# A change to a kernel

A Trainium2 kernel in raw Bass. Each change is traced through the code before it is run; then its result is given, and at the end why.

## The inputs

From the reference program:

~~~python
D_MODEL = 1024
BATCH = 1
SEQ = 512
DEPTH = 1
GDN_HEADS = 8
GDN_HEAD_DIM = 128
GDN_WIDTH = GDN_HEADS * GDN_HEAD_DIM
CONV_WIDTH = 4
GDN_CHUNK = 64
FOX_HEADS = 16
FOX_HEAD_DIM = 64
FOX_WIDTH = FOX_HEADS * FOX_HEAD_DIM
FOX_BLOCK = 128
D_FF = -(-8 * D_MODEL // (3 * 256)) * 256
EPS = 1e-6
IN_SPLITS = (
    GDN_WIDTH, GDN_WIDTH, GDN_WIDTH,
    GDN_WIDTH,
    GDN_HEADS, GDN_HEADS,
    FOX_WIDTH, FOX_WIDTH, FOX_WIDTH,
    FOX_HEADS,
    FOX_WIDTH,
    D_MODEL, D_MODEL,
)
D_IN = sum(IN_SPLITS)
kernel_name = "hybrid_gdn_fox_gated_merge"
_drawn_inputs = setup_inputs
def setup_inputs(seed: int = 0) -> dict:
    key = jax.random.key(seed)
    ks = jax.random.split(key, 20)
    f32 = jnp.float32
    def dense(k, fan_in, fan_out):
        return jax.random.normal(k, (DEPTH, fan_in, fan_out), f32) * fan_in ** -0.5
    def gain(k, n):
        return 1.0 + 0.02 * jax.random.normal(k, (DEPTH, n), f32)
    x = jax.random.normal(ks[0], (BATCH, SEQ, D_MODEL), f32)
    dt = jnp.exp(jax.random.uniform(ks[5], (DEPTH, GDN_HEADS), f32,
                                    minval=np.log(1e-3), maxval=np.log(1e-1)))
    return {
        "x": x,
        "norm_mix_w": gain(ks[1], D_MODEL),
        "w_in": dense(ks[2], D_MODEL, D_IN),
        "conv_w": jax.random.normal(ks[3], (DEPTH, CONV_WIDTH, 3 * GDN_WIDTH), f32) * CONV_WIDTH ** -0.5,
        "a_log": jnp.log(jax.random.uniform(ks[4], (DEPTH, GDN_HEADS), f32, minval=1.0, maxval=16.0)),
        "dt_bias": dt + jnp.log(-jnp.expm1(-dt)),
        "gdn_norm_w": gain(ks[6], GDN_HEAD_DIM),
        "fox_f_bias": jax.random.uniform(ks[7], (DEPTH, FOX_HEADS), f32, minval=1.0, maxval=4.0),
        "w_branch_a": dense(ks[8], GDN_WIDTH, D_MODEL),
        "w_branch_b": dense(ks[9], FOX_WIDTH, D_MODEL),
        "w_out": dense(ks[10], D_MODEL, D_MODEL),
        "norm_ffn_w": gain(ks[11], D_MODEL),
        "w_gate": dense(ks[12], D_MODEL, D_FF),
        "w_up": dense(ks[13], D_MODEL, D_FF),
        "w_down": dense(ks[14], D_FF, D_MODEL),
        "norm_final_w": 1.0 + 0.02 * jax.random.normal(ks[15], (D_MODEL,), f32),
    }
def setup_inputs(seed=0):
    import zlib
    import numpy as np
    out = dict(_drawn_inputs(seed))
    spreads = {}
    factors = {'norm_mix_w': 4.354, 'gdn_norm_w': 8.0, 'norm_ffn_w': 13.378, 'norm_final_w': 8.189}
    for name, (base, spread) in spreads.items():
        noise = np.random.default_rng([zlib.crc32(name.encode()), seed]).standard_normal(out[name].shape)
        drawn = base * np.exp(spread * noise) if base else spread * noise
        out[name] = __import__('jax').numpy.asarray(drawn.astype(out[name].dtype))
    for name, factor in factors.items():
        out[name] = (out[name] * factor).astype(out[name].dtype)
    return out
~~~

## The kernel

This version passes the check below. Parts that the changes do not touch are left out, as marked.

~~~python
from contextlib import ExitStack
import concourse.bass as bass
from concourse import mybir
ALU = mybir.AluOpType
ACT = mybir.ActivationFunctionType
AX = mybir.AxisListType
F32 = mybir.dt.float32
F32R = mybir.dt.float32r
BF16 = mybir.dt.bfloat16
P = 128
EPS = 1e-6
NEG = -1e30
def hybrid_block(nc, x, norm_mix_w, w_in, conv_w, a_log, dt_bias, gdn_norm_w, fox_f_bias, w_branch_a,
                 w_branch_b, w_out, norm_ffn_w, w_gate, w_up, w_down, norm_final_w, out):
    _, T, D = x.shape
# ... lines 16 to 18 left out
    FD = D // FH
    TAPS = conv_w.shape[1]
    F = w_gate.shape[2]
    C = P
    TT, KT, FT = T // P, D // P, F // P
    NCONV = 3 * H
# ... lines 25 to 31 left out
    UNIT = KT * P
    QKV0 = 0
# ... lines 34 to 37 left out
    FFN0 = OUT0 + KT // 4
    DOWN0 = FFN0 + 2 * FT // 4
    NMIX, NFFN, GNW = TAPS * NCONV, TAPS * NCONV + KT, TAPS * NCONV + 2 * KT
# ... lines 41 to 47 left out
    LINE = 32
    BS = 16
    NB = P // BS
    with ExitStack() as ctx:
        def sem(name):
            return ctx.enter_context(nc.semaphore(name))
        def keep(name, shape, dt=F32):
            return ctx.enter_context(nc.sbuf_tensor(name, shape, dt))
        h_hi = keep("h_hi", [P, KT, T], F32R)
        h_lo = keep("h_lo", [P, KT, T], F32R)
        raw = keep("raw", [P, 4, UNIT])
        w_hi = keep("w_hi", [P, 2, UNIT], F32R)
        w_lo = keep("w_lo", [P, 2, UNIT], F32R)
        mixT = keep("mixT", [P, KT, T])
        ident = keep("ident", [P, P])
        step = keep("step", [P, 7 * P])
        after = keep("after", [P, P])
# ... lines 65 to 67 left out
        eye = keep("eye", [P, LINE])
# ... lines 69 to 72 left out
        prm = keep("prm", [P, P])
        gate = keep("gate", [P, 2, T])
        tmp = keep("tmp", [P, 2, T])
        ss = keep("ss", [P, LINE])
        ms_half = keep("ms_half", [P, LINE])
        ms = keep("ms", [P, LINE])
        rstd = keep("rstd", [P, LINE])
        with ExitStack() as part:
# ... lines 81 to 90 stand in the diff
            pad_gdn = sb("pad_gdn", [P, LINE])
            qkv = sb("qkv", [P, NCONV, T])
            o = sb("o", [P, H, C])
            Tm = sb("Tm", [P, H, C])
            Zm = sb("Zm", [P, H, C])
# ... lines 96 to 102 left out
            Kd = sb("Kd", [P, H, C])
# ... lines 104 to 116 left out
            sp = sb("sp", [P, TT, 3 * H])
# ... lines 118 to 133 left out
            c1 = sb("c1", [P, H])
            oss = sb("oss", [P, H])
            osc = sb("osc", [P, H])
            cv = tmp
# ... lines 138 to 144 stand in the diff
            pad_fox = sb("pad_fox", [P, 13 * LINE])
            vT = sb("vT", [P, T])
            v2 = sb("v2", [P, TT, 2, P], F32R)
            q2 = sb("q2", [P, 2, T], F32R)
            k2 = sb("k2", [P, 2, T], F32R)
            kl2 = sb("kl2", [P, 2, T], F32R)
            zt = sb("zt", [P, T])
            NS = TT * (TT + 1) // 2 * P
            with ExitStack() as exact:
                probs = exact.enter_context(nc.sbuf_tensor("probs", [P, 2 * NS], F32))
# ... lines 155 to 167 left out
            def sb(name, shape, dt=F32):
                return part.enter_context(nc.sbuf_tensor(name, shape, dt))
# ... lines 170 to 173 left out
        with ExitStack() as part:
            def sb(name, shape, dt=F32):
                return part.enter_context(nc.sbuf_tensor(name, shape, dt))
# ... lines 177 to 179 left out
            x2T = sb("x2T", [P, KT, T])
# ... lines 181 to 184 left out
        ps = ctx.enter_context(nc.psum_tensor("ps", [P, 8, 512], F32))
        x_loaded = [sem(f"x_loaded{t}") for t in range(TT)]
        prm_loaded = sem("prm_loaded")
        small_loaded = sem("small_loaded")
        w_loaded = [sem(f"w_loaded{s}") for s in range(4)]
        w_high = sem("w_high")
        w_low = sem("w_low")
        unit_done = sem("unit_done")
        consts_ready = sem("consts_ready")
        prm_turned = sem("prm_turned")
        prm_ready = sem("prm_ready")
        sq_summed = sem("sq_summed")
# ... lines 197 to 209 stand in the diff
        gate_sums = sem("gate_sums")
        gexp_ready = sem("gexp_ready")
        cum_taken = sem("cum_taken")
        cum_stored = sem("cum_stored")
# ... lines 214 to 235 left out
        eye_ready = sem("eye_ready")
# ... lines 237 to 318 left out
        x2_copied = sem("x2_copied")
        x2_turned = sem("x2_turned")
        diag_ready = sem("diag_ready")
        wide_done = sem("wide_done")
        wide_ready = sem("wide_ready")
# ... lines 324 to 366 left out
        for bank, some in ((4, (1, 2, 3, 4, 5, 6, 7, 8, 10)), (5, (9, 11, 12, 13, 14)), (0, (15,))):
            col = 0
            for row in some:
                ROW_AT[row] = ps[:, bank, col:col + H * (row + 1)].rearrange("p (h n) -> p h n", h=H)
                col += H * (row + 1)
            assert col <= 512
        QUADS = [slice(q, q + 2 * BS) for q in range(0, P, 2 * BS)]
        TASKS = [(h, b) for h in range(2) for b in range(TT)]
        START = [h * NS + b * (b + 1) // 2 * P for h, b in TASKS]
# ... lines 376 to 390 stand in the diff
                if not first:
                    sp.wait_ge(w_low, 4 * q + r - 3)
                sp.dma_start(raw[:, r, :].rearrange("p (k n) -> p k n", n=src.shape[2]), src)\
                    .then_inc(w_loaded[r], 16)
            load(0, 0, col_tile(w_in, 0), True)
# ... lines 396 to 405 stand in the diff
            with sp.Fori(1, NCONV // 4) as i:
                for r in range(4):
                    load(i, r, col_tile(w_in, i * (4 * P) + r * P))
            with sp.Fori(0, TT // 2) as i:
                for n in range(2 * FILL):
                    c2, u = divmod(n, FILL)
                    load(i * 3 + (GATE0 + n // 4), n % 4,
                         col_tile(w_in, i * (4 * P) + (GATES[u // 2] + (2 * c2 + u % 2) * P)))
# ... lines 414 to 416 left out
            for s in range(2):
                sp.wait_ge(gate_stored[s], 16 * (3 * KT // 2) + LEAD[gate_stored[s]])
# ... lines 419 to 424 left out
            def load_gates(i):
                for r in range(2):
                    sp.wait_ge(y_sum, led(y_sum, i * 2 + r - 1))
# ... lines 428 to 460 left out
        def _(pool):
            pool.memset(ident[:, :], 0.0).then_inc(consts_ready, 1)
            pool.memset(step[:, :], 1.0).then_inc(consts_ready, 1)
            pool.memset(after[:, :], 1.0).then_inc(consts_ready, 1)
            pool.memset(low[:, :], 1.0).then_inc(consts_ready, 1)
            pool.memset(tri_neg[:, :], -1.0).then_inc(consts_ready, 1)
            pool.memset(blk_neg[:, :], -1.0).then_inc(consts_ready, 1)
            pool.memset(ident_b[:, :], 0.0).then_inc(consts_ready, 1)
            pool.memset(mask_b[:, :], 0.0).then_inc(consts_ready, 1)
            pool.memset(half_neg[:, :], -0.5).then_inc(consts_ready, 1)
            pool.memset(own_neg[:, 0:NB], -1.0).then_inc(consts_ready, 1)
            pool.wait_ge(consts_ready, 10)
# ... lines 473 to 475 left out
            select(ident[:, :], [[-1, P]], 0, 1, ALU.not_equal, 1.0).then_inc(consts_ready, 1)
            def power(dst, src, n):
                return pool.tensor_tensor(dst, src, half_neg[:, 0:n], ALU.pow)
            def low_part(q, r):
                pool.wait_ge(w_high, 4 * q + r + 1)
                pool.tensor_tensor(w_lo[:, r % 2, :], raw[:, r, :], w_hi[:, r % 2, :], ALU.subtract)\
                    .then_inc(w_low, 1)
            def units(first, n):
# ... lines 484 to 494 stand in the diff
            tri = tri_neg[:, :].rearrange("p (b j) -> p b j", j=BS)
# ... lines 496 to 504 stand in the diff
            select(v, [[-2 * BS, P // (2 * BS)], [0, BS]], 0, 1, ALU.is_ge, 0.0).then_inc(consts_ready, 1)
            pool.wait_ge(consts_ready, 19)
            select(v, [[2 * BS, P // (2 * BS)], [0, BS]], BS - 1, -1, ALU.is_ge, 0.0).then_inc(consts_ready, 1)
# ... lines 508 to 516 stand in the diff
                if n < TT * FILL + AHEAD:
                    low_part(GATE0 + (n + 2) // 4, (n + 2) % 4)
            def decay_rows(c):
                if c > 0:
                    pool.wait_ge(L_ready, 2 * c)
                    pool.wait_ge(qk_ready, 2 * c)
                for rows, half_g in ((gm_hi, g_hi), (gm_lo, g_lo)):
                    pool.tensor_tensor(rows[:, :, :], after[:, :].unsqueeze(1).broadcast_to([P, H, C]),
# ... lines 525 to 533 left out
            for c in range(TT):
                n = c * FILL + AHEAD
                pool.wait_ge(k_sums, c + 1)
                power(rn[:, H:2 * H], nsum[:, H:2 * H], H).then_inc(rk_ready, 1)
# ... lines 538 to 574 left out
            pool.wait_ge(ms_ready, TT + 1)
            power(rstd[:, 0:TT], ms[:, 0:TT], TT).then_inc(rstd_ready, 1)
# ... lines 577 to 581 left out
            for t in range(TT):
                pool.wait_ge(ms_ready, TT + 1 + t + 1)
                power(rstd[:, t:t + 1], ms[:, t:t + 1], 1).then_inc(rstd_ready, 1)
        @block.scalar
        def _(act):
            def high_part(q, r, first=False):
                act.wait_ge(w_loaded[r], 16 * q + 16)
                if not first:
                    act.wait_ge(unit_done, 4 * q + r - 1)
# ... lines 591 to 629 stand in the diff
                    act.activation(gb[:, :, :], gb[:, :, :], ACT.Exp, scale=-1.0).then_inc(gate_exp, 1)
                    act.activation(alog[:, :], alog[:, :], ACT.Exp).then_inc(gate_exp, 1)
                    act.wait_ge(gate_exp, 2)
                    act.activation(gabs[:, :, :], gabs[:, :, :], ACT.Ln, bias=1.0).then_inc(gate_exp, 1)
            for r in range(4):
                conv(2, r)
                if r == 0:
                    act.wait_ge(gate_sums, 2)
                    act.activation(cum[:, :], ps[0:FH, 6, :], ACT.Copy).then_inc(cum_taken, 1)
# ... lines 639 to 646 left out
            act.wait_ge(conv_out, NCONV)
# ... lines 648 to 669 left out
            def chunk(c):
# ... lines 671 to 686 left out
                for b in range(NB // 2, NB):
                    act.activation(Zm[:, :, b * BS:(b + 1) * BS], Wb[:, :, :], ACT.Copy,
                                   scale=own_neg[:, b:b + 1]).then_inc(Z_right, 1)
# ... lines 690 to 709 left out
                for h in range(H if c > 0 else 0):
                    act.wait_ge(qs_done, c * 2 - 2 + h // 4 + 1)
                    act.activation(o[:, h, :], bank4(4 + h // 4)[:, h % 4, :], ACT.Copy,
                                   scale=gexp[:, 0, c * H + h:c * H + h + 1]).then_inc(qs_ready, 1)
# ... lines 714 to 725 left out
            def fox(i, products, attention):
# ... lines 727 to 752 left out
                if products:
                    high_ahead(q, 1)
                    act.wait_ge(unit_done, 4 * q + 2)
                    for h in range(2):
                        act.activation(q2[0:FD, h, :], ps[h * FD:(h + 1) * FD, 1, :], ACT.Copy,
                                       scale=FD ** -0.5).then_inc(q_taken, 1)
# ... lines 759 to 819 left out
            def half_squares(a):
                act.wait_ge(x2_turned, 4 * a + 4)
                for t in range(TT):
                    act.activation(gin[:, t // 2, t % 2, :], ps[:, 4 + t, :], ACT.Square,
                                   accum_out=ss[:, a * TT + t:a * TT + t + 1]).then_inc(sq_summed, 1)
            for j in range(KT):
                high_ahead(OUT0 + j // 4, j % 4)
                act.wait_ge(unit_done, OUT0 * 4 + j + 1)
                act.activation(h_hi[:, j, :], ps[:, j % 4, :], ACT.Copy,
                               scale=prm[:, NFFN + j:NFFN + j + 1]).then_inc(h_high, 1)
# ... lines 830 to 832 left out
            def silu(i, k):
                act.wait_ge(ffn_scaled, led(ffn_scaled, i * 2 + k + 1))
                act.activation(gate[:, k, :], gate[:, k, :], ACT.Silu).then_inc(ffn_gate, 1)
            def f_high(i, k):
                act.wait_ge(ffn_mul, led(ffn_mul, i * 2 + k + 1))
                act.activation(f_hi[:, bass.ds(i * 2 + k, 1), :], tmp[:, k:k + 1, :], ACT.Copy)\
                    .then_inc(ffn_high, 1)
# ... lines 840 to 846 stand in the diff
                    f_high(i - 1, 1)
                high_ahead(i + FFN0, 1)
                high_ahead(i + FFN0, 2)
                silu(i, 1)
                f_high(i, 0)
                high_ahead(i + FFN0, 3)
# ... lines 853 to 859 left out
            for t in range(TT):
                act.wait_ge(down_done, t + 1)
                act.activation(raw[:, t, :], ps[:, 2 * t:2 * t + 2, :].rearrange("p b n -> p (b n)"),
                               ACT.Square, accum_out=ss[:, 2 * TT + t:2 * TT + t + 1]).then_inc(sq_summed, 1)
        @block.vector
        def _(dve):
            def copy(dst, src):
                return dve.tensor_copy(dst, src)
            def split(hi, lo, src, high, low_, n):
# ... lines 869 to 906 stand in the diff
                        dve.wait_ge(conv_tap, q * 12 + 3 * r + n - 1)
                    dve.scalar_tensor_tensor(
                        out=cv[:, r % 2, n:T], in0=ps[:, r, 0:T - n],
                        scalar=prm[:, bass.ds(q * 4 + ((TAPS - 1 - n) * NCONV + r), 1)],
# ... lines 911 to 927 stand in the diff
                    dve.scalar_tensor_tensor(out=gv[:, :, H:3 * H], in0=sums[:, :, 2 * H:32], scalar=-1.0,
                                             in1=bias_ff[:, :].unsqueeze(1).broadcast_to([P, TT, FH]),
                                             op0=ALU.mult, op1=ALU.subtract).then_inc(small_taken, 1)
                    copy(gb[:, :, :], sums[:, :, H:2 * H]).then_inc(small_taken, 1)
                if r == 2:
                    dve.wait_ge(gate_exp, 5)
                    dve.scalar_tensor_tensor(out=sp[:, :, :], in0=gv[:, :, :], scalar=0.0, in1=gabs[:, :, :],
                                             op0=ALU.max, op1=ALU.add).then_inc(gate_step, 1)
                    dve.tensor_scalar(gb[:, :, :], gb[:, :, :], 1.0, None, ALU.add).then_inc(gate_step, 1)
# ... lines 937 to 944 left out
                    copy(g_hi[:, :], g[:, :]).then_inc(g_split, 1)
# ... lines 946 to 948 left out
                    dve.wait_ge(consts_ready, 22)
                    copy(upto[:, :], step[:, 3 * P:4 * P]).then_inc(g_split, 1)
# ... lines 951 to 967 left out
            def chunk(c):
# ... lines 969 to 1023 left out
                for row in range(1, BS):
                    at = step0 + 2 * (row - 1)
# ... lines 1026 to 1167 left out
            def first_pair():
# ... lines 1169 to 1180 left out
                dve.tensor_tensor(v2[:, :, :, FD:P], ps[:, 5, :].rearrange("p (t h n) -> p t h n", t=TT, h=2),
                                  v2[:, :, :, 0:FD].bitcast(F32), ALU.subtract).then_inc(v_ready, 1)
                for h in range(2):
                    dve.wait_ge(k_taken, 2 * h + 2)
                    for v in range(2):
                        dve.tensor_tensor(kl2[v * FD:(v + 1) * FD, h, :], ps[h * FD:(h + 1) * FD, 2, :],
                                          k2[0:FD, h, :].bitcast(F32), ALU.subtract).then_inc(k_ready, 1)
# ... lines 1188 to 1195 left out
            for j in range(KT):
                quad, r = j // 4, j % 4
                dve.wait_ge(ab_gate, j + 1)
                for k in range(2):
                    dve.wait_ge(unit_done, (2 * quad + k + AB0) * 4 + r + 1)
                    dve.tensor_tensor(gin[:, j % 2, k, :], gin[:, j % 2, k, :], ps[:, 4 * k + r, :], ALU.mult)\
                        .then_inc(ab_mul, 1)
                dve.wait_ge(y_low, led(y_low, j - 1))
                dve.wait_ge(ab_mul, led(ab_mul, 2 * j + 2))
                dve.tensor_tensor(tmp[:, j % 2, :], gin[:, j % 2, 0, :], gin[:, j % 2, 1, :], ALU.add)\
# ... lines 1206 to 1212 stand in the diff
            dve.wait_ge(ms_halved, 1)
            dve.wait_ge(sq_summed, 3 * TT)
# ... lines 1215 to 1225 stand in the diff
                                  f_hi[:, bass.ds(i * 2 + k, 1), :].bitcast(F32), ALU.subtract)\
                    .then_inc(ffn_low, 1)
            def ffn_pair(i, k, first=False):
                j = i * 2 + k
                dve.wait_ge(unit_done, (i + FFN0) * 4 + 2 * k + 1)
                dve.tensor_tensor(gate[:, k, :], ps[:, 2 * k, :], rstdb[:, :], ALU.mult)\
# ... lines 1232 to 1236 left out
                dve.wait_ge(unit_done, (i + FFN0) * 4 + 2 * k + 2)
# ... lines 1238 to 1242 left out
                dve.tensor_tensor(tmp[:, k, :], tmp[:, k, :], gate[:, k, :], ALU.mult).then_inc(ffn_mul, 1)
# ... lines 1244 to 1250 left out
            for t in range(TT + 1):
                if t < TT:
                    dve.wait_ge(sq_summed, 3 * TT + t + 1)
                    mean_square(t, 2 * TT + t)
                if t > 0:
                    dve.wait_ge(rstd_ready, TT + 1 + t)
                    dve.scalar_tensor_tensor(
                        out=x_res[:, t - 1, :], in0=ps[:, 2 * t - 2:2 * t, :].rearrange("p b n -> p (b n)"),
                        scalar=rstd[:, t - 1:t], in1=wfin, op0=ALU.mult, op1=ALU.mult)\
                        .then_inc(fin_ready, 1)
        @block.tensor
        def _(pe):
            def turn(dst, src):
# ... lines 1264 to 1274 stand in the diff
            def product(bank, wts, acts, n):
                wl, xl, k = PASSES[n]
                return pe.matmul(ps[:, bank, :], wts[wl][k], acts[xl][:, k, :], start=(n == 0),
                                 stop=(n == len(PASSES) - 1))
            def slot(r):
                return [[half_w[:, r % 2, k * P:(k + 1) * P] for k in range(KT)] for half_w in (w_hi, w_lo)]
            def unit(q, r, hi, lo, tasks=(), last_input=None, at=None, bank=0):
                pe.wait_ge(w_low, 4 * q + r + 1)
                tasks = list(tasks)
                every = max(1, len(PASSES) // max(1, len(tasks)))
                for n in range(len(PASSES)):
                    if last_input and n == len(PASSES) - 3:
                        pe.wait_ge(*last_input)
                    if tasks and (n in at if at else n % every == every - 1):
                        tasks.pop(0)()
                    last = product(bank + r, slot(r), (hi, lo), n)
                last.then_inc(unit_done, 1)
                for task in tasks:
                    task()
            pe.wait_ge(consts_ready, 11)
# ... lines 1295 to 1303 stand in the diff
                    order += [3 * k, 3 * k + 1] if k < KT else []
                    order += [3 * (k - lag) + 2] if k >= lag else []
                pe.wait_ge(w_high, r + 1)
# ... lines 1307 to 1330 stand in the diff
                        last = turn(ps[:, 5, t * 64:(t + 1) * 64], smT[:, t * P:(t + 1) * P])
                    last.then_inc(small_back, 1)
            def conv_gates():
                pe.wait_ge(consts_ready, 22)
                pe.wait_ge(gate_step, 4)
                for n, lhs in enumerate((step[:, 3 * P:4 * P], after[:, :], step[:, 4 * P:5 * P])):
                    last = pe.matmul(ps[:, 5, n * TT * H:(n + 1) * TT * H], lhs, g[:, :], start=True, stop=True)
                last.then_inc(gate_sums, 1)
                for t in range(TT):
# ... lines 1340 to 1347 stand in the diff
                for r in range(4):
                    conv(i, r)
            pe.wait_ge(cum_taken, 1)
            def mm(dst, lhs, rhs):
                return pe.matmul(dst, lhs, rhs, start=True, stop=True)
            def decay(c):
                pe.wait_ge(gm_ready, 2 * c + 2)
                for a in range(2):
                    for rows in (gm_hi, gm_lo):
                        last = pe.matmul(ps[:, a, :], upto[:, :], half(rows, a).rearrange("p h c -> p (h c)"),
                                         start=(rows is gm_hi), stop=(rows is gm_lo))
                    last.then_inc(D_done, 1)
            at = [0]
            def fill(m):
                for _ in range(m):
# ... lines 1363 to 1367 left out
                    last = product(6 + n % 2, slot(r), (h_hi, h_lo), k)
                    if k == len(PASSES) - 1:
                        last.then_inc(unit_done, 1)
                    at[0] += 1
            def chunk(c):
# ... lines 1373 to 1379 left out
                def per_head(a, do, sem_):
                    for h in range(4):
                        last = do(h, 4 * a + h)
# ... lines 1383 to 1424 left out
                def pair(r, do, sem_):
                    left, right = PAIRS[r]
                    for m in range(H):
                        last = do(m, left, right)
# ... lines 1429 to 1484 left out
            def o_turns(c, bank=2):
                pe.wait_ge(of_ready, led(of_ready, c + 1))
                for a in range(2):
                    for h in range(4):
                        last = turn(bank4(bank + a)[:, h, :], ofn[:, 4 * a + h, :])
# ... lines 1490 to 1498 left out
            def fox(i, products, attention):
# ... lines 1500 to 1519 left out
                def probs_turn(h):
                    def go():
# ... lines 1522 to 1526 left out
                        for bank, parts in TURNED:
                            for k, col in parts:
                                for b in range(k, TT):
                                    s = START[h * TT + b] + k * P
                                    last = turn(ps[:, bank, col + (b - k) * P:col + (b - k + 1) * P], probs[:, s:s + P])
                            last.then_inc(probs_turned, 1)
                    return go
                def values(h):
                    def go():
# ... lines 1536 to 1538 left out
                        for k in range(TT):
                            s, n = h * NS + KSTART[k], (TT - k) * P
                            for at, half_p in enumerate((pT_hi, pT_lo)):
                                last = pe.matmul(ps[:, 7 - h, k * P:T], v2[:, k, h, :], half_p[:, s:s + n],
# ... lines 1543 to 1545 left out
                def v_turn():
                    pe.wait_ge(v_taken, i + 1)
                    for b in range(TT):
                        last = turn(ps[:, 5, b * P:(b + 1) * P], vT[:, b * P:(b + 1) * P])
# ... lines 1550 to 1587 left out
            def x2_turn(j):
                def go():
                    pe.wait_ge(x2_copied, j + 1)
                    if j == 4:
                        pe.wait_ge(sq_summed, 2 * TT)
                    for t in range(TT):
                        last = turn(ps[:, 4 + t, j % 4 * P:(j % 4 + 1) * P], x2T[:, j, t * P:(t + 1) * P])
                    last.then_inc(x2_turned, 1)
                return go
            pe.wait_ge(ab_mul, led(ab_mul, 2 * KT - 2))
# ... lines 1598 to 1609 stand in the diff
                for r in range(4):
                    if not first:
# ... lines 1612 to 1620 stand in the diff
                ffn(i)
            def down(k):
                q, r = DOWN0 + k // 4, k % 4
                pe.wait_ge(w_low, 4 * q + r + 1)
                passes = ((f_hi, w_hi), (f_hi, w_lo), (f_lo, w_hi))
# ... lines 1626 to 1629 left out
                for at, (t, n, p) in enumerate(order):
# ... lines 1631 to 1633 left out
                    last = pe.matmul(ps[:, 2 * t + n, :], xt[:, k, t * P:(t + 1) * P],
                                     wt[:, r % 2, n * 512:n * 512 + 512], start=(k == 0 and p == 0),
                                     stop=(k == FT - 1 and p == 2))
                    if k == FT - 1 and (n, p) == (1, 2):
                        last.then_inc(down_done, 1)
# ... lines 1639 to 1652 left out
def kernel(**inputs):
# ... lines 1654 to 1663 left out
    shape = arrays["in_x"].shape
# ... lines 1665 to 1668 left out
~~~

## The check

Each version is built for the chip and then run in the instruction-level simulator with its race detector on. The run must end, and the outputs must be finite and agree with the reference within bounds. A version can fail by a data race, a semaphore race, a deadlock, NaN or inf, wrong values, a read of memory that it has not written, or a refusal by the build. The simulator fills memory that was never written with NaN and refuses most reads of bytes that still belong to an earlier tile.

## Change 1, to the kernel above

~~~diff
--- before.py
+++ after.py
@@ -81,10 +81,14 @@
             def sb(name, shape, dt=F32):
                 return part.enter_context(nc.sbuf_tensor(name, shape, dt))
             x_nat = sb("x_nat", [P, TT, D])
-            xn = sb("xn", [P, TT, D])
             prm_rows = sb("prm_rows", [P, P])
             wsm = sb("wsm", [P, KT, 32])
             wsm_both = sb("wsm_both", [P, KT, 64], F32R)
+            row_rstd = sb("row_rstd", [P, T])
+            hs = sb("hs", [P, 3, T])
+            pad_raw = sb("pad_raw", [P, 170 * LINE])
+            hr_hi = sb("hr_hi", [P, KT, T], F32R)
+            hr_lo = sb("hr_lo", [P, KT, T], F32R)
         with ExitStack() as part:
             def sb(name, shape, dt=F32):
                 return part.enter_context(nc.sbuf_tensor(name, shape, dt))
@@ -138,7 +142,7 @@
             X = Yn
             w = Tm
             sums = Lc[:, :, :].rearrange("p h s -> p (h s)").rearrange("p (t n) -> p t n", t=TT)
-            smT = Kd[0:64, 0:4, :].rearrange("p a n -> p (a n)")
+            smT = gate[0:64, 0, :]
         with ExitStack() as part:
             def sb(name, shape, dt=F32):
                 return part.enter_context(nc.sbuf_tensor(name, shape, dt))
@@ -197,13 +201,13 @@
         ms_ready = sem("ms_ready")
         ms_halved = sem("ms_halved")
         rstd_ready = sem("rstd_ready")
-        x_scaled = sem("x_scaled")
+        conv_scaled = sem("conv_scaled")
+        hs_ready = sem("hs_ready")
+        hs_scaled = sem("hs_scaled")
         x_turned = sem("x_turned")
         h_high = sem("h_high")
         h_low = sem("h_low")
         wsm_high = sem("wsm_high")
-        wsm_ready = sem("wsm_ready")
-        small_summed = sem("small_summed")
         small_taken = sem("small_taken")
         gate_exp = sem("gate_exp")
         gate_step = sem("gate_step")
@@ -376,15 +380,12 @@
         TURNED = ((4, ((0, 0),)), (5, ((1, 0),)), (6, ((2, 0), (3, 2 * P))))
         COLS = [(0, 4 * P), (4 * P, 7 * P), (7 * P, 10 * P)]
         KSTART = [0, 4 * P, 7 * P, 9 * P]
+        NORMED = ((0,), (1, 2), (3,), (4,), (5,), (6,), (7,), ())
         @block.sync
         def _(sp):
             x_tiles = x[0].rearrange("(t p) d -> p t d", p=P)
             for t in range(TT):
                 sp.dma_start(x_nat[:, t, :], x_tiles[:, t, :]).then_inc(x_loaded[t], 16)
-            for row, src in ((0, conv_w[0].rearrange("w (n p) -> (w n) p", p=P)),
-                             (NMIX, norm_mix_w[0].rearrange("(n p) -> n p", p=P)),
-                             (NFFN, norm_ffn_w[0].rearrange("(n p) -> n p", p=P)), (GNW, gdn_norm_w)):
-                sp.dma_start(prm_rows[row:row + src.shape[0], :], src).then_inc(prm_loaded, 16)
             def col_tile(wt, col):
                 return wt[0].rearrange("(k p) n -> p k n", p=P)[:, :, bass.ds(col, P)]
             def load(q, r, src, first=False):
@@ -396,10 +397,10 @@
             for s, n in LEAD.items():
                 sp.sem_inc(s, n)
             w_cols = w_in[0].rearrange("(k p) n -> p k n", p=P)
+            for r in range(1, 4):
+                load(0, r, col_tile(w_in, r * P), True)
             sp.dma_start(wsm[:, :, 0:2 * H], w_cols[:, :, GA:GA + 2 * H]).then_inc(small_loaded, 16)
             sp.dma_start(wsm[:, :, 2 * H:32], w_cols[:, :, FF:FF + FH]).then_inc(small_loaded, 16)
-            for r in range(1, 4):
-                load(0, r, col_tile(w_in, r * P), True)
             sp.dma_start(bias_dt[:, :], dt_bias[0].partition_broadcast(P)).then_inc(small_loaded, 16)
             sp.dma_start(bias_ff[:, :], fox_f_bias[0].partition_broadcast(P)).then_inc(small_loaded, 16)
             sp.dma_start(alog[:, :], a_log[0].partition_broadcast(P)).then_inc(small_loaded, 16)
@@ -484,11 +485,6 @@
                 with pool.Fori(0, n) as i:
                     for r in range(4):
                         low_part(i + first, r)
-            def row_power(t):
-                pool.wait_ge(ms_ready, t + 1)
-                power(rstd[:, t:t + 1], ms[:, t:t + 1], 1).then_inc(rstd_ready, 1)
-            row_power(0)
-            row_power(1)
             select(step[:, :], [[1, 7 * P]], -3 * P, -1, ALU.is_ge, 0.0).then_inc(consts_ready, 1)
             select(after[:, :], [[-1, P]], 0, 1, ALU.is_gt, 0.0).then_inc(consts_ready, 1)
             select(low[:, :], [[-1, P]], 0, 1, ALU.is_ge, 0.0).then_inc(consts_ready, 1)
@@ -496,9 +492,6 @@
             select(tri, [[-BS, NB], [-1, BS]], 0, 1, ALU.is_gt, 0.0).then_inc(consts_ready, 1)
             pool.wait_ge(consts_ready, 15)
             select(tri, [[BS, NB], [0, BS]], BS - 1, -1, ALU.is_ge, 0.0).then_inc(consts_ready, 1)
-            row_power(2)
-            row_power(3)
-            low_part(QKV0, 0)
             select(ident_b[:, :], [[-1, P]], 0, 1, ALU.not_equal, 1.0).then_inc(consts_ready, 1)
             select(mask_b[:, :], [[-1, P]], 0, 1, ALU.is_ge, NEG).then_inc(consts_ready, 1)
             v = blk_neg[:, :].rearrange("p (r s) -> p r s", s=BS)
@@ -508,9 +501,22 @@
             select(own_neg[:, 0:NB], [[-BS, NB]], 0, 1, ALU.is_ge, 0.0).then_inc(consts_ready, 1)
             pool.wait_ge(consts_ready, 21)
             select(own_neg[:, 0:NB], [[BS, NB]], BS - 1, -1, ALU.is_ge, 0.0).then_inc(consts_ready, 1)
-            for r in range(1, 4):
-                low_part(QKV0, r)
-            units(QKV0 + 1, NCONV // 4 - 1)
+            def raw_sum(k):
+                if k >= 3:
+                    pool.wait_ge(h_low, KT + k - 2)
+                pool.wait_ge(h_low, k + 1)
+                pool.tensor_tensor(hs[:, k % 3, :], hr_hi[:, k, :].bitcast(F32), hr_lo[:, k, :].bitcast(F32), ALU.add)\
+                    .then_inc(hs_ready, 1)
+            low_part(QKV0, 0)
+            low_part(QKV0, 1)
+            pool.wait_ge(ms_ready, TT)
+            power(rstd[:, 0:TT], ms[:, 0:TT], TT).then_inc(rstd_ready, TT)
+            for r in range(2, 8):
+                low_part(QKV0 + r // 4, r % 4)
+                raw_sum(r - 2)
+            raw_sum(6)
+            raw_sum(7)
+            units(QKV0 + 2, NCONV // 4 - 2)
             low_part(GATE0, 0)
             low_part(GATE0, 1)
             def ahead(n):
@@ -591,39 +597,55 @@
                 act.activation(w_hi[:, r % 2, :], raw[:, r, :], ACT.Copy).then_inc(w_high, 1)
             def high_ahead(q, r):
                 high_part(q if r < 2 else q + 1, (r + 2) % 4)
-            def norm_high(col):
-                for k in range(KT):
-                    act.wait_ge(x_turned, k + 1)
-                    act.activation(h_hi[:, k, :], ps[:, k, :], ACT.Copy,
-                                   scale=prm[:, col + k:col + k + 1]).then_inc(h_high, 1)
-            for t in range(TT):
+            def square(t):
                 act.wait_ge(x_loaded[t], 16)
-                act.activation(xn[:, t, :], x_nat[:, t, :], ACT.Square,
+                if t > 0:
+                    act.wait_ge(sq_summed, t)
+                act.activation(gate[:, :, :].rearrange("p a n -> p (a n)"), x_nat[:, t, :], ACT.Square,
                                accum_out=ss[:, t:t + 1]).then_inc(sq_summed, 1)
+            for row, src in ((0, conv_w[0].rearrange("w (n p) -> (w n) p", p=P)),
+                             (NMIX, norm_mix_w[0].rearrange("(n p) -> n p", p=P)),
+                             (NFFN, norm_ffn_w[0].rearrange("(n p) -> n p", p=P)), (GNW, gdn_norm_w)):
+                act.dma_start(prm_rows[row:row + src.shape[0], :], src).then_inc(prm_loaded, 16)
             act.wait_ge(prm_turned, 1)
             act.activation(prm[:, 0:NPRM], ps[:, 7, 0:NPRM], ACT.Copy).then_inc(prm_ready, 1)
-            high_part(0, 0, True)
+            for t in range(TT - 1):
+                square(t)
             act.wait_ge(prm_ready, 1)
-            norm_high(NMIX)
+            for k in range(KT):
+                act.wait_ge(x_turned, k + 1)
+                act.activation(hr_hi[:, k, :], ps[:, k, :], ACT.Copy,
+                               scale=prm[:, NMIX + k:NMIX + k + 1]).then_inc(h_high, 1)
+            act.wait_ge(w_high, 1)
             high_part(0, 1, True)
-            def conv(q, r, first=False):
+            square(TT - 1)
+            def conv(q, r, first=False, raw_h=False):
                 high_ahead(q, r)
-                act.wait_ge(unit_done, 4 * q + r + 1)
+                if raw_h:
+                    if first and r == 0:
+                        act.wait_ge(wide_done, 1)
+                        act.activation(row_rstd[:, :], ps[:, 7, :], ACT.Copy).then_inc(wide_ready, 1)
+                    act.wait_ge(conv_scaled, 4 * q + r + 1)
+                else:
+                    act.wait_ge(unit_done, 4 * q + r + 1)
                 if not (first and r < 2):
                     act.wait_ge(conv_out, 4 * q + r - 1)
                 act.activation(cv[:, r % 2, :], ps[:, r, :], ACT.Copy,
                                scale=prm[:, bass.ds(4 * q + (3 * NCONV + r), 1)]).then_inc(conv_seed, 1)
+                for k in NORMED[4 * q + r] if raw_h else ():
+                    act.wait_ge(hs_scaled, k + 1)
+                    act.activation(h_hi[:, k, :], hs[:, k % 3, :], ACT.Copy).then_inc(h_high, 1)
                 act.wait_ge(conv_tap, 12 * q + 3 * r + 3)
                 act.activation(qkv[:, bass.ds(4 * q + r, 1), :], cv[:, r % 2:r % 2 + 1, :], ACT.Silu)\
                     .then_inc(conv_out, 1)
             for r in range(4):
-                conv(0, r, True)
+                conv(0, r, True, True)
             act.wait_ge(small_unit, 1)
             act.activation(smT, ps[0:64, 4, :], ACT.Copy).then_inc(small_copied, 1)
             for r in range(4):
-                conv(1, r)
+                conv(1, r, raw_h=True)
                 if r == 1:
-                    act.wait_ge(small_taken, 3)
+                    act.wait_ge(small_taken, 6)
                     act.activation(gabs[:, :, :], gv[:, :, :], ACT.Abs).then_inc(gate_exp, 1)
                     act.wait_ge(gate_exp, 1)
                     act.activation(gabs[:, :, :], gabs[:, :, :], ACT.Exp, scale=-1.0).then_inc(gate_exp, 1)
@@ -840,7 +862,7 @@
             def ffn(i, first=False):
                 high_ahead(i + FFN0, 0)
                 if first:
-                    act.wait_ge(wide_done, 1)
+                    act.wait_ge(wide_done, 2)
                     act.activation(rstdb[:, :], ps[:, 4, :], ACT.Copy).then_inc(wide_ready, 1)
                 silu(i, 0)
                 if not first:
@@ -869,38 +891,42 @@
                 copy(hi, src).then_inc(high, 1)
                 dve.wait_ge(high, n + 1)
                 dve.tensor_tensor(lo, src, hi.bitcast(F32), ALU.subtract).then_inc(low_, 1)
-            def norm_low(n, col, kept=False):
+            def norm_low(n, col):
                 for k in range(KT):
                     dve.wait_ge(h_high, KT * n + k + 1)
-                    dve.scalar_tensor_tensor(out=h_lo[:, k, :], in0=ps[:, k % (4 if kept else KT), :],
+                    dve.scalar_tensor_tensor(out=h_lo[:, k, :], in0=ps[:, k % 4, :],
                                              scalar=prm[:, col + k:col + k + 1],
                                              in1=h_hi[:, k, :].bitcast(F32), op0=ALU.mult,
                                              op1=ALU.subtract).then_inc(h_low, 1)
-                    if kept:
-                        copy(x2T[:, k, :], ps[:, k % 4, :]).then_inc(x2_copied, 1)
+                    copy(x2T[:, k, :], ps[:, k % 4, :]).then_inc(x2_copied, 1)
             def mean_square(t, col):
                 dve.tensor_scalar(ms[:, t:t + 1], ss[:, col:col + 1], 1.0 / D, EPS, ALU.mult, ALU.add)\
                     .then_inc(ms_ready, 1)
-            def scale_row(t):
-                dve.wait_ge(rstd_ready, t + 1)
-                dve.tensor_scalar(xn[:, t, :], x_nat[:, t, :], rstd[:, t:t + 1], None, ALU.mult)\
-                    .then_inc(x_scaled, 1)
-            for t in range(TT):
-                dve.wait_ge(sq_summed, t + 1)
-                mean_square(t, t)
-                if t > 0:
-                    scale_row(t - 1)
-            scale_row(TT - 1)
-            norm_low(0, NMIX)
-            dve.wait_ge(small_loaded, 16 * 5)
-            copy(wsm_both[:, :, 0:32], wsm[:, :, :]).then_inc(wsm_high, 1)
+            dve.wait_ge(w_loaded[0], 16)
+            copy(w_hi[:, 0, :], raw[:, 0, :]).then_inc(w_high, 1)
+            for k in range(KT):
+                dve.wait_ge(h_high, k + 1)
+                dve.scalar_tensor_tensor(out=hr_lo[:, k, :], in0=ps[:, k, :], scalar=prm[:, NMIX + k:NMIX + k + 1],
+                                         in1=hr_hi[:, k, :].bitcast(F32), op0=ALU.mult, op1=ALU.subtract)\
+                    .then_inc(h_low, 1)
+            dve.wait_ge(sq_summed, TT)
+            dve.tensor_scalar(ms[:, 0:TT], ss[:, 0:TT], 1.0 / D, EPS, ALU.mult, ALU.add).then_inc(ms_ready, TT)
+            def diagonal(ready):
+                dve.tensor_tensor(tmp[:, 0, :].rearrange("p (t n) -> p t n", t=TT),
+                                  ident[:, :].unsqueeze(1).broadcast_to([P, TT, P]),
+                                  rstd[:, 0:TT].unsqueeze(2).broadcast_to([P, TT, P]), ALU.mult).then_inc(ready, 1)
+            dve.wait_ge(rstd_ready, TT)
             dve.wait_ge(consts_ready, 11)
-            dve.tensor_reduce(eye[:, 0:BS], ident[:, :].rearrange("p (b j) -> p j b", j=BS), AX.X, ALU.add)\
-                .then_inc(eye_ready, 1)
-            dve.wait_ge(wsm_high, 1)
-            dve.tensor_tensor(wsm_both[:, :, 32:64], wsm[:, :, :], wsm_both[:, :, 0:32].bitcast(F32), ALU.subtract)\
-                .then_inc(wsm_ready, 1)
-            def conv(q, r):
+            diagonal(diag_ready)
+            def conv(q, r, raw_h=False):
+                if raw_h:
+                    dve.wait_ge(wide_ready, 1)
+                    dve.wait_ge(unit_done, 4 * q + r + 1)
+                    dve.tensor_tensor(ps[:, r, :], ps[:, r, :], row_rstd[:, :], ALU.mult).then_inc(conv_scaled, 1)
+                    for k in NORMED[4 * q + r]:
+                        dve.wait_ge(hs_ready, k + 1)
+                        dve.tensor_tensor(hs[:, k % 3, :], hs[:, k % 3, :], row_rstd[:, :], ALU.mult)\
+                            .then_inc(hs_scaled, 1)
                 dve.wait_ge(conv_seed, q * 4 + r + 1)
                 for n in range(1, TAPS):
                     if n > 1:
@@ -911,17 +937,34 @@
                         in1=cv[:, r % 2, n:T], op0=ALU.mult, op1=ALU.add).then_inc(conv_tap, 1)
                 dve.wait_ge(conv_tap, q * 12 + 3 * r + 3)
                 dve.sem_inc(conv_bank, 1)
-            for r in range(4):
-                conv(0, r)
+                for k in NORMED[4 * q + r] if raw_h else ():
+                    dve.wait_ge(h_high, KT + k + 1)
+                    dve.tensor_tensor(h_lo[:, k, :], hs[:, k % 3, :], h_hi[:, k, :].bitcast(F32), ALU.subtract)\
+                        .then_inc(h_low, 1)
+            conv(0, 0, True)
+            conv(0, 1, True)
+            dve.wait_ge(small_loaded, 16 * 5)
+            copy(wsm_both[:, :, 0:32], wsm[:, :, :]).then_inc(wsm_high, 1)
+            dve.wait_ge(consts_ready, 11)
+            dve.tensor_reduce(eye[:, 0:BS], ident[:, :].rearrange("p (b j) -> p j b", j=BS), AX.X, ALU.add)\
+                .then_inc(eye_ready, 1)
+            dve.wait_ge(wsm_high, 1)
+            dve.tensor_tensor(wsm_both[:, :, 32:64], wsm[:, :, :], wsm_both[:, :, 0:32].bitcast(F32), ALU.subtract)\
+                .then_inc(wsm_high, 1)
+            for r in range(2, 4):
+                conv(0, r, True)
             small = ps[:, 5, 0:TT * 64].rearrange("p (t n) -> p t n", t=TT)
             for r in range(4):
-                conv(1, r)
+                conv(1, r, True)
                 if r == 0:
                     dve.wait_ge(small_back, 1)
-                    copy(sums, small[:, :, 32:64]).then_inc(small_summed, 1)
-                    dve.wait_ge(small_summed, 1)
-                    dve.tensor_tensor(sums, small[:, :, 0:32], sums, ALU.add).then_inc(small_summed, 1)
-                    dve.wait_ge(small_summed, 2)
+                    copy(sums, small[:, :, 32:64]).then_inc(small_taken, 1)
+                    dve.wait_ge(small_taken, 1)
+                    dve.tensor_tensor(sums, small[:, :, 0:32], sums, ALU.add).then_inc(small_taken, 1)
+                    dve.wait_ge(small_taken, 2)
+                    dve.tensor_tensor(sums, sums, rstd[:, 0:TT].unsqueeze(2).broadcast_to([P, TT, 32]), ALU.mult)\
+                        .then_inc(small_taken, 1)
+                    dve.wait_ge(small_taken, 3)
                     dve.tensor_tensor(gv[:, :, 0:H], sums[:, :, 0:H],
                                       bias_dt[:, :].unsqueeze(1).broadcast_to([P, TT, H]), ALU.add)\
                         .then_inc(small_taken, 1)
@@ -1206,7 +1249,7 @@
                     .then_inc(y_sum, 1)
                 dve.wait_ge(y_sum, led(y_sum, j + 1))
                 split(y_hi[:, j, :], y_lo[:, j, :], tmp[:, j % 2, :], y_high, y_low, j)
-            norm_low(1, NFFN, True)
+            norm_low(2, NFFN)
             dve.wait_ge(sq_summed, 2 * TT)
             dve.tensor_scalar(ms_half[:, 0:TT], ss[:, 0:TT], 1.0 / D, EPS, ALU.mult, ALU.add)\
                 .then_inc(ms_halved, 1)
@@ -1215,11 +1258,8 @@
             dve.scalar_tensor_tensor(out=ms[:, 0:TT], in0=ss[:, TT:2 * TT], scalar=1.0 / D,
                                      in1=ms_half[:, 0:TT], op0=ALU.mult, op1=ALU.add).then_inc(ms_ready, 1)
             dve.wait_ge(rstd_ready, TT + 1)
-            dve.tensor_tensor(tmp[:, 0, :].rearrange("p (t n) -> p t n", t=TT),
-                              ident[:, :].unsqueeze(1).broadcast_to([P, TT, P]),
-                              rstd[:, 0:TT].unsqueeze(2).broadcast_to([P, TT, P]), ALU.mult)\
-                .then_inc(diag_ready, 1)
-            dve.wait_ge(wide_ready, 1)
+            diagonal(diag_ready)
+            dve.wait_ge(wide_ready, 2)
             def f_low(i, k):
                 dve.wait_ge(ffn_high, led(ffn_high, i * 2 + k + 1))
                 dve.tensor_tensor(f_lo[:, bass.ds(i * 2 + k, 1), :], tmp[:, k:k + 1, :],
@@ -1264,11 +1304,11 @@
                 return pe.transpose(dst, src, ident[:src.shape[0], :src.shape[0]])
             def turn_rows():
                 for t in range(TT):
-                    pe.wait_ge(x_scaled, t + 1)
+                    pe.wait_ge(x_loaded[t], 16)
                     for k in range(KT):
                         if (t, k) == (0, KT - 1):
                             pe.wait_ge(prm_ready, 1)
-                        last = turn(ps[:, k, t * P:(t + 1) * P], xn[:, t, k * P:(k + 1) * P])
+                        last = turn(ps[:, k, t * P:(t + 1) * P], x_nat[:, t, k * P:(k + 1) * P])
                         if t == TT - 1:
                             last.then_inc(x_turned, 1)
             PASSES = [(wl, xl, k) for k in range(KT) for wl, xl in ((0, 0), (0, 1), (1, 0))]
@@ -1295,9 +1335,13 @@
             pe.wait_ge(prm_loaded, 64)
             turn(ps[:, 7, 0:NPRM], prm_rows[0:NPRM, :]).then_inc(prm_turned, 1)
             turn_rows()
-            def conv(q, r):
+            def conv(q, r, raw_h=False, last_h=None):
                 pe.wait_ge(conv_bank, q * 4 + r + 1)
-                unit(q, r, h_hi, h_lo)
+                unit(q, r, hr_hi if raw_h else h_hi, hr_lo if raw_h else h_lo, (), last_h)
+            def row_factor():
+                pe.wait_ge(consts_ready, 12)
+                pe.wait_ge(diag_ready, 1)
+                pe.matmul(ps[:, 7, :], step[:, 4 * P:5 * P], tmp[:, 0, :], start=True, stop=True).then_inc(wide_done, 1)
             def first_conv(r, lag):
                 order = []
                 for k in range(KT + lag):
@@ -1307,24 +1351,26 @@
                 for at, n in enumerate(order):
                     if r == 0 and n % 3 == 0:
                         pe.wait_ge(h_low, n // 3 + 1)
+                    if r == 1 and at == 18:
+                        row_factor()
                     if n == 2:
                         pe.wait_ge(w_low, r + 1)
                     wl, xl, k = PASSES[n]
-                    last = pe.matmul(ps[:, r, :], slot(r)[wl][k], (h_hi, h_lo)[xl][:, k, :], start=(at == 0),
+                    last = pe.matmul(ps[:, r, :], slot(r)[wl][k], (hr_hi, hr_lo)[xl][:, k, :], start=(at == 0),
                                      stop=(at == len(order) - 1))
                 last.then_inc(unit_done, 1)
             first_conv(0, 3)
             first_conv(1, KT)
             for r in range(2, 4):
-                conv(0, r)
-            pe.wait_ge(wsm_ready, 1)
+                conv(0, r, True)
+            pe.wait_ge(wsm_high, 2)
             for k in range(KT):
-                for half_h in (h_hi, h_lo):
+                for half_h in (hr_hi, hr_lo):
                     last = pe.matmul(ps[0:64, 4, :], wsm_both[:, k, :], half_h[:, k, :],
-                                     start=(k == 0 and half_h is h_hi), stop=(k == KT - 1 and half_h is h_lo))
+                                     start=(k == 0 and half_h is hr_hi), stop=(k == KT - 1 and half_h is hr_lo))
             last.then_inc(small_unit, 1)
             for r in range(4):
-                conv(1, r)
+                conv(1, r, True)
                 if r == 0:
                     pe.wait_ge(small_copied, 1)
                     for t in range(TT):
@@ -1340,8 +1386,9 @@
                     last = pe.matmul(ps[0:FH, 6, t * P:T], sp[:, t, H:3 * H], step[:, 3 * P:3 * P + T - t * P],
                                      start=(t == 0), stop=(t == TT - 1))
                 last.then_inc(gate_sums, 1)
+            pe.wait_ge(h_low, 2 * KT - 1)
             for r in range(4):
-                conv(2, r)
+                conv(2, r, False, (h_low, 2 * KT) if r == 0 else None)
                 if r == 0:
                     conv_gates()
             with pe.Fori(3, NCONV // 4) as i:
@@ -1598,12 +1645,12 @@
             pe.wait_ge(y_low, led(y_low, KT - 1))
             for j in range(KT):
                 if j >= 4:
-                    pe.wait_ge(h_low, KT + j - 3)
+                    pe.wait_ge(h_low, 2 * KT + j - 3)
                     pe.wait_ge(x2_copied, j - 3)
                 unit(OUT0 + j // 4, j % 4, y_hi, y_lo, [x2_turn(j - 1), residual(j)] if j else [residual(j)],
                      None if j else (y_low, led(y_low, KT)), (19, 22) if j else (22,))
             def wide_row():
-                pe.wait_ge(diag_ready, 1)
+                pe.wait_ge(diag_ready, 2)
                 pe.matmul(ps[:, 4, :], step[:, 4 * P:5 * P], tmp[:, 0, :], start=True, stop=True)\
                     .then_inc(wide_done, 1)
             def ffn(i, first=False):
@@ -1612,9 +1659,9 @@
                         s = ffn_up if r % 2 else ffn_scaled
                         pe.wait_ge(s, led(s, i * 2 + r // 2 - 1))
                     tasks = ([x2_turn(KT - 1)], [wide_row], [], [])[r] if first else ()
-                    unit(i + FFN0, r, h_hi, h_lo, tasks, (h_low, 2 * KT) if first and r == 0 else None,
+                    unit(i + FFN0, r, h_hi, h_lo, tasks, (h_low, 3 * KT) if first and r == 0 else None,
                          (20,) if r else (16,))
-            pe.wait_ge(h_low, 2 * KT - 1)
+            pe.wait_ge(h_low, 3 * KT - 1)
             pe.wait_ge(x2_copied, KT - 1)
             ffn(0, True)
             with pe.Fori(1, FT // 2) as i:
~~~

### Trace

1. The hunks in order.
- Buffers: `xn` goes; `row_rstd`, `hs` (3 slots of T), `pad_raw`, `hr_hi` and `hr_lo` come. `smT` moves from `Kd` to `gate[0:64, 0, :]`.
- Semaphores: `conv_scaled`, `hs_ready`, `hs_scaled` are new; `x_scaled`, `wsm_ready`, `small_summed` go.
- `NORMED` maps eight conv units to the k-tiles normalised during each.
- SP: the `prm_rows` DMAs leave; the loads of units 1 to 3 move ahead of the small loads.
- Pool: the row powers go; `raw_sum` is interleaved with `low_part`; `power` increments `rstd_ready` by TT.
- ACT: issues the `prm_rows` DMAs, squares into `gate`, fills `hr_hi`, copies `row_rstd`; `conv` gains `raw_h`.
- DVE: splits weight unit 0, fills `hr_lo`, builds `diagonal`, scales PSUM banks 0 to 3 and `hs` in place, forms `h_lo`; `sums` gets an rstd factor.
- PE: turns raw x, runs `row_factor` into bank 7, runs units 0 to 7 on `hr_*`; later `h_low`, `diag_ready` and `wide_done` counts rise.

2. Start of the kernel. ACT squares tiles 0, 1, 2 into `gate`, each waiting for `sq_summed` t. It then takes eight turned banks into `hr_hi`, waits for `w_high` 1 and runs `high_part(0, 1, True)`, then `square(3)`. DVE produces `w_high` 1 by `copy(w_hi[:, 0, :], raw[:, 0, :])` after `w_loaded[0]`, before any wait on ACT. ACT's own increment follows its wait for 1, so `w_high` counts 1 and 2 have one producer each. `gate` is 2 × 512 = 1024 columns, equal to D, so the square fits.

3. The rstd row. DVE waits for `sq_summed` 4, increments `ms_ready` by 4; Pool, past `low_part(0, 0)` and `low_part(0, 1)`, computes `rstd`. Could Pool be stuck at `low_part(0, 1)`? It needs `w_high` 2, which ACT gives without anything later on Pool's stream. DVE's `diagonal` then writes `tmp[:, 0, :]`. PE reaches `row_factor` at position 18 of `first_conv(1, KT)`, after 16 high-weight passes and the `w_low` 2 wait at position 16. Nothing there needs a later event, so `wide_done` 1 arrives.
The increments by TT on compute instructions are a side question: the Trainium skill's overview says compute semaphores go by 1. Printed code uses `sp.sem_inc(s, n)` with a table value, which is a different instruction, so this remains a small build doubt.

4. Bank 7 and `cv`. `row_factor` overwrites bank 7, which held turned tile 7. `first_conv(0, 3)` waits for `h_low` up to 8, and DVE's eighth `h_low` follows `h_high` 8, so both readers are finished. `cv` is `tmp`, and ACT writes `cv[:, 0]` only after `wide_done` 1, when PE has read the diagonal. Both close. The block `step[:, 4 * P:5 * P]` is all ones, since j − 3P − p is positive there, and PE waits for `consts_ready` 12, the select of `step`. The matmul therefore puts rstd on every partition.

5. Unit 0 of the conv, three engines together. ACT `conv(0, 0)` calls `high_ahead(0, 0)`, that is `high_part(0, 2)`, which waits for `unit_done` 1 and gives `w_high` 3. Pool's loop trip r=2 does `low_part(0, 2)` (needs `w_high` 3) and `raw_sum(0)`, giving `hs_ready` 1. DVE scales bank 0 (`conv_scaled` 1), waits for `hs_ready` 1, scales `hs` slot 0 (`hs_scaled` 1). ACT seeds, waits for `hs_scaled` 1, writes `h_hi[:, 0]`, `h_high` 9. The taps and `h_lo` follow. Unit 0 completes.

6. Unit 1, with `NORMED[1] = (1, 2)`. ACT `conv(0, 1)` calls `high_ahead(0, 1)`; `(r + 2) % 4` is 3 and r < 2 keeps q at 0, so this is `high_part(0, 3)`, giving `w_high` 4. Pool trip r=3 does `low_part(0, 3)` and `raw_sum(1)`, giving `hs_ready` 2.
DVE scales bank 1, then takes k=1: `hs_ready` 2 is met, `hs_scaled` becomes 2. Then k=2: `dve.wait_ge(hs_ready, k + 1)` asks for 3. Who gives `hs_ready` 3?

7. It comes from `raw_sum(2)`, in Pool trip r=4. That trip first runs `low_part(QKV0 + r // 4, r % 4)`, with `QKV0 = 0`, hence `low_part(1, 0)`: `pool.wait_ge(w_high, 4 * q + r + 1)` asks for 5. `raw_sum(2)` stands behind that wait on Pool's own stream.
The increments of `w_high` in order are: DVE 1; `high_part(0, 1)` 2; `high_part(0, 2)` 3; `high_part(0, 3)` 4; `high_part(1, 0)` 5. The fifth is `high_ahead(0, 2)`, where r=2 selects q + 1 and (2 + 2) % 4 = 0. It is the first line of ACT's `conv(0, 2)`.

8. Can ACT reach `conv(0, 2)`? In `conv(0, 1)` it waits for `conv_scaled` 2 (met) and writes the seed, then runs `for k in NORMED[4 * q + r]`. For k=1, `hs_scaled` 2 is met. For k=2, `act.wait_ge(hs_scaled, k + 1)` asks for 3. DVE gives `hs_scaled` 3 only after `hs_ready` 3.
The ring is complete: ACT waits for `hs_scaled` 3 from DVE; DVE waits for `hs_ready` 3 from Pool; Pool waits for `w_high` 5 from ACT, at a later line of ACT's stream. Each wait blocks its own stream.

9. Can anything else break the ring? `w_high` is raised elsewhere only by ACT's `high_part` and DVE's single copy of unit 0. `hs_ready` and `hs_scaled` have one printed producer each and are new names, so no left-out passing line can raise them, and the LEAD table predates them. The slot wait `h_low` KT + k − 2 applies only for k ≥ 3, so it plays no part. PE cannot help: it runs `conv(0, 2)`, which needs `w_low` 3 (met), then unit 3 with `w_low` 4, and later stops for lack of `w_low` 5.

10. Remaining places. Had `NORMED[1]` reached only k=1, the pattern of later entries would matter: entry 2 takes k=3, whose `raw_sum(3)` stands behind `low_part(1, 1)`, needing `w_high` 6 from ACT's `conv(0, 3)`. ACT in `conv(0, 2)` would wait for `hs_scaled` 4. So that entry has the same ring one unit later. The shifted counts (`h_low` 2 * KT and 3 * KT, `diag_ready` 2, `wide_done` 2, `small_taken` 6 from three sums steps and three gates) agree with the added increments. How the first part's buffers overlay the second cannot be formed from the printed lines.

11. Weighing. The ring of ACT, DVE and Pool during conv unit 1 depends on no timing: it is met on every schedule, early in the run. The increment by TT is a lesser doubt about the build, and the SBUF overlay is open. The forecast is a hang: ACT stuck at `hs_scaled` 3, DVE at `hs_ready` 3, Pool at `w_high` 5.

Verdict before the run: it deadlocks (chance of passing: 3 in 100).

### Result

The version deadlocked.

~~~text
DeadlockException: Deadlock detected!
simulate(): machine quiescent with 46 timeline(s) still parked — deadlock:
  core 0 I-2035: parked on SemWait { wait: SyncWait { sync_type: semaphore, id: 121, ant_name: Some("hs_ready"), wait_mode: sem_ge_imm, wait_value: Some(3), wait_reg: None }, receive_overhead_ns: 7 }
  core 0 I-3840: parked on SemWait { wait: SyncWait { sync_type: semaphore, id: 126, ant_name: Some("wsm_high"), wait_mode: sem_ge_imm, wait_value: Some(2), wait_reg: None }, receive_overhead_ns: 29 }
[cut]
~~~

## Trying a fix

Steps 6 to 8 found it: the message's `hs_ready` 3 is DVE's wait for k=2 in unit 1; its `wsm_high` 2 is PE's consequent wait. Step 10's later `NORMED` entries repeat it, so entry u must name only tile u, which Pool sums right after `low_part` of unit u+2.

~~~diff
--- before.py
+++ after.py
@@ -381,5 +381,5 @@
         COLS = [(0, 4 * P), (4 * P, 7 * P), (7 * P, 10 * P)]
         KSTART = [0, 4 * P, 7 * P, 9 * P]
-        NORMED = ((0,), (1, 2), (3,), (4,), (5,), (6,), (7,), ())
+        NORMED = ((0,), (1,), (2,), (3,), (4,), (5,), (6,), (7,))
         @block.sync
         def _(sp):
~~~

Unit u now needs `raw_sum(u)`, behind `w_high` u+3, which ACT gives as its unit u starts. Slot waits look back three units. Tile 7 lands in unit 7, which needs nothing behind PE's `h_low` 16 wait inside unit 8, and all eight tiles stay in order. No count or space total changes. The remaining risk is a hidden fault, chiefly the overlay of `hr_hi` and `hr_lo` by left-out buffers. Chance of passing: 77 in 100.

The patched version passed the check.

The run confirms that one tile per unit breaks the ring and that the check finds no second fault behind it; the patched version was not run on a chip. It cures the fault; tiles 2 to 7 are each normalised one unit later than the change had planned. "Right after `low_part` of unit u+2" and "behind `w_high` u+3" hold only for tiles 0 to 5: Pool runs `raw_sum(6)` and `raw_sum(7)` after the `low_part` of unit 7, behind `w_high` 8. "Later `NORMED` entries repeat it" is too wide: entries 5 and 6 needed only `w_high` 8, which `conv(1, 1)` gives. "Must name only tile u" is false too: by the printed waits entry 5 could take tiles 5 and 6, and reordering Pool's loop is another possible place for a fix.

## Why change 1 failed

The deciding rule comes from the code: each stream stops at its wait, so an item queued behind that wait cannot release it. Before the change, ACT's and DVE's conv code asked Pool for nothing but the low weight halves, through PE's `unit_done`; `high_ahead` supplied their `w_high` two units early. A chip would hang too (not run); the Trainium skill's page on debugging hangs names unsatisfiable semaphore waits as a cause.

The trace in hindsight. Steps 6 to 8 decided it. Step 1 is loose where DVE "splits weight unit 0": DVE makes only the high half, and Pool's `low_part(QKV0, 0)` still makes the low half. Step 9 is false where PE "later stops for lack of `w_low` 5": after unit 3 PE first meets `pe.wait_ge(wsm_high, 2)`, and DVE raises `wsm_high` only after `conv(0, 1)`. The ring is unaffected.

Step 3's doubt about `.then_inc(rstd_ready, TT)` is settled for the build, since the simulator ran; the patched version keeps that line. Step 10's open SBUF overlay rested on left-out lines; the patched version leaves those buffers as they are and passes. Step 10's second ring, at `NORMED` entry 2, is true of the failing loop, though the run stopped before it; the patch removes it, since that entry now takes k=2, and `raw_sum(2)` does not stand behind `low_part(1, 1)`.

To carry over. When a change interleaves two jobs on one engine's stream, list for each wait in it which engine must advance, and check that this engine's earlier waits do not need, directly or through other engines, an item queued behind that wait.
